# Macaron transformer block: two feed-forwards around gated two-branch attention

A Trainium2 kernel in raw Bass, and a series of changes to it. Each change is traced through the code, then its result is given.

The kernel runs a gated feed-forward, a two-branch attention mixer with a top-k index, and a second feed-forward, all on one core. Weights stream through a ring of `RING` slots: the sync queue loads them, ACT makes `w_high`, DVE makes the remainder `w_low`, and PE forms three products per block into `pair_a` and `pair_b`. Activations are transposed by PE into `turn` (or `att_turn`), then split by ACT (`part_high`) and DVE (`part_low`) into `h_high`, `h_low` and their like. Attention runs inside a loop over `XN` head groups, four jobs per trip, with its logits, transposes and value products placed between the weight units. Counted semaphores such as `units_done`, `turned_low`, `logits_biased` and `y_ready` carry all ordering between the engines.

## The inputs

The reference program's inputs, by name, type and shape:

~~~text
x: float32 [1, 256, 2048]
norm_ffn1: float32 [1, 2048]
w1_ffn1: float32 [1, 2048, 5504]
w3_ffn1: float32 [1, 2048, 5504]
w2_ffn1: float32 [1, 5504, 2048]
norm_mix: float32 [1, 2048]
w_in: float32 [1, 2048, 7888]
q_norm_a: float32 [1, 64]
k_norm_a: float32 [1, 64]
sinks_a: float32 [1, 16]
q_norm_b: float32 [1, 64]
k_norm_b: float32 [1, 64]
rel_bias: float32 [32, 32]
w_branch_a: float32 [1, 1024, 2048]
w_branch_b: float32 [1, 1024, 2048]
w_out: float32 [1, 2048, 2048]
norm_ffn2: float32 [1, 2048]
w1_ffn2: float32 [1, 2048, 5504]
w3_ffn2: float32 [1, 2048, 5504]
w2_ffn2: float32 [1, 5504, 2048]
~~~

## The kernel

This version passes the check below. Parts that the changes do not touch are left out, as marked.

~~~python
import concourse.bass as bass
from concourse import mybir
from contextlib import ExitStack
def macaron_block(nc, t, out):
    f32 = mybir.dt.float32
    f32r = mybir.dt.float32r
    ALU = mybir.AluOpType
    ACT = mybir.ActivationFunctionType
    AX = mybir.AxisListType
    P = 128
    S, D = t["x"].shape
    F = t["w1_ffn1"].shape[1]
    M = S // P
    N = 512
    KD = D // P
    KF = F // P
    XN = D // N
    FN = F // N
    TAIL = F - FN * N
    PAIR = 2
    RING = 4
    EPS = 1e-6
    HD = 64
    HEADS, KV, GROUP = 16, 4, 4
    IDX = 16
    TOPK = 64
    QA, KA, VA, QB, KB, VB, QI, KI, WI, GATES = 0, 1024, 1280, 1536, 2560, 2624, 2688, 3712, 3776, 3792
    HEAD_COLS = [KB, KB + 2 * N, KB + N]
    SHORT = GATES - HEAD_COLS[1]
    IN_CHUNKS = 8 + 2 * XN
    IN_UNITS = KD // PAIR
    MASKED = -1e30
    TAKEN = -3e38
    REL = 384
    JOBS = [("a", 0), ("a", 1), ("b", 0), ("b", 1)]
    FIRST_JOB = 3
    FIRST_HEAD = 3
    PER_GATE_STEPS = 25
    UP_UNITS = 2 * KD // PAIR
    DOWN_UNITS = (KF + 1) // PAIR
    UP1 = 0
    DOWN1 = UP1 + (FN + 1) * UP_UNITS
    IN = DOWN1 + XN * DOWN_UNITS
    BRANCH = IN + IN_CHUNKS * IN_UNITS
    OUT = BRANCH + XN * IN_UNITS
    UP2 = OUT + XN * IN_UNITS
    DOWN2 = UP2 + (FN + 1) * UP_UNITS
    ALL_UNITS = DOWN2 + XN * DOWN_UNITS
    UP1_BEFORE = 2
    TURN_UP1 = XN - 1
    TURN_DOWN1 = TURN_UP1 + FN + 1
    TURN_IN = TURN_DOWN1 + XN
    TURN_BRANCH = TURN_IN + XN
    TURN_OUT = TURN_BRANCH + XN
    DIRECT = 3
    TURN_UP2 = TURN_OUT + XN
    TURN_DOWN2 = TURN_UP2 + FN + 1
    def in_pairs(w):
        return w.rearrange("(u k p) n -> u p k n", k=PAIR, p=P)
    with ExitStack() as ctx:
        def sb(name, shape, dt=f32):
            return ctx.enter_context(nc.sbuf_tensor(name, shape, dt))
        def pb(name, shape):
            return ctx.enter_context(nc.psum_tensor(name, shape, f32))
        def sem(name):
            return ctx.enter_context(nc.semaphore(name))
# ... lines 67 to 96 left out
        G_BYTES = (KF + 1) * S * 4
        MIXER = 2 * KD * S * 4
        TEMPS = MIXER + M * 2 * D * 4
# ... lines 100 to 102 left out
        def at(name, shape, offset, dt=f32):
            return nc.alloc_sbuf_tensor_at(name, shape, dt, offset=region + offset)
# ... lines 105 to 129 left out
        bias_dram = nc.dram_tensor("bias_dram", (P, 2 * HEADS, S), f32, kind="Internal").ap()
        line_dram = nc.dram_tensor("line_dram", (32, REL), f32, kind="Internal").ap()
# ... lines 132 to 139 left out
        low_ready = sem("low_ready")
        units_done = sem("units_done")
        consts_in = sem("consts_in")
        ident_in = sem("ident_in")
        gain_in = sem("gain_in")
        first_gain_in = sem("first_gain_in")
        x_in = [sem(f"x_in{i}") for i in range(XN)]
        x_ready = sem("x_ready")
        x_squared = sem("x_squared")
        small_done = sem("small_done")
        rstd_ready = sem("rstd_ready")
        silu_ready = sem("silu_ready")
        pending_ready = sem("pending_ready")
# ... lines 153 to 194 left out
        def place(base, c, per, u):
            return (base + u) % RING, c * (per // RING) + (base // RING + u // RING)
        def count(base, c, per, u):
            return c * per + (base + u + 1)
        @block.sync
        def _(sp):
            def load(view, col, cols, base, c, per, u, first=False):
                slot, _ = place(base, 0, per, u)
                behind = count(base, c, per, u) - RING
# ... lines 204 to 211 left out
            def load_x(n):
                sp.dma_start(x_sb[:, :, n * N:(n + 1) * N],
                             t["x"].rearrange("(m p) d -> p m d", p=P)[:, :, n * N:(n + 1) * N]).then_inc(x_in[n], 16)
# ... lines 215 to 223 left out
            def load_down(w2, base, n, col, half):
                for u in range(DOWN_UNITS):
                    k0 = u * PAIR * P
                    k1 = min(F, k0 + PAIR * P)
                    load(w2[k0:k1, :].rearrange("(k p) n -> p k n", p=P), col, N, base, n,
                         2 * DOWN_UNITS, half * DOWN_UNITS + u)
# ... lines 230 to 238 left out
            def load_chunk(w, col, base, c, per, u0):
                for u in range(IN_UNITS):
                    load(w[u], col, N, base, c, per, u0 + u)
# ... lines 242 to 260 left out
        def _(act):
            def weights_high(base, c, per, u, k=PAIR, first=False):
                slot, filled = place(base, c, per, u)
                act.wait_ge(raw_landed[slot], filled * 16 + 16)
                if not first:
                    act.wait_ge(units_done, count(base, c, per, u) - RING)
                nc.scalar.activation(w_high[:, slot, 0:k], w_raw[:, slot, 0:k], ACT.Copy).then_inc(high_ready, 1)
            def settle():
                act.sem_inc(settled, 1)
            def part_high(dst, number, src=turn):
                act.wait_ge(turned, number + 1)
                settle()
                nc.scalar.activation(dst, src[:], ACT.Copy).then_inc(turned_high, 1)
            def square(n, number):
                act.wait_ge(x_ready, number + 1)
                act.wait_ge(x_squared, XN + number)
                for m in range(M):
                    last = nc.scalar.activation(silu[:, m, :], x_sb[:, m, bass.ds(n * N, N)], ACT.Square,
                                                accum_out=ssq[:, m, bass.ds(n, 1)])
                last.then_inc(x_squared, 1)
            def silu_of_chunk(base, c, done, cols, turn0):
                act.wait_ge(units_done, count(base, c, UP_UNITS, UP_UNITS // 2 - 1))
                act.wait_ge(rstd_ready, done)
                act.wait_ge(pending_ready, c + turn0)
                for m in range(M):
                    last = nc.scalar.activation(silu[:, m, 0:cols], pair_a[:, m, 0:cols], ACT.Silu,
                                                scale=rstd[:, m:m + 1])
                last.then_inc(silu_ready, 1)
            def ffn(up, down, turn_up, turn_down, done, x0, direct, final):
                with act.Fori(0, FN) as c:
                    for b in range(2, UP_UNITS + 2):
                        weights_high(up, c, UP_UNITS, b + RING)
                        if b == UP_UNITS // 2 - 1:
                            silu_of_chunk(up, c, done, N, turn_up + 1 - direct)
                    if not final:
                        act.wait_ge(line_saved, 16)
                    part_high(g_high[:, bass.ds(c * 4, 4), :], c + (turn_up + 1))
                for b in range(2, UP_UNITS + 2):
                    weights_high(up, FN, UP_UNITS, b + RING)
                    if b == UP_UNITS // 2 - 1:
                        silu_of_chunk(up, FN, done, TAIL, turn_up + 1 - direct)
                part_high(g_high[:, FN * 4:FN * 4 + 4, :], turn_down)
                for n in range(XN):
                    for b in range(2, DOWN_UNITS + 2):
                        v = n * DOWN_UNITS + b + RING
                        if down + v >= ALL_UNITS:
                            continue
                        weights_high(down, 0, 2, v, k=1 if v < XN * DOWN_UNITS and v % DOWN_UNITS == DOWN_UNITS - 1 else PAIR)
                        if b == DOWN_UNITS - 1:
                            pass
                        if b == DOWN_UNITS - 1 and not final:
                            square(n, x0 + n)
                    if not final:
                        part_high(h_high[:, 4 * n:4 * n + 4, :], turn_down + 1 + n)
                    else:
                        act.wait_ge(x_ready, x0 + n + 1)
                        act.dma_start(out.rearrange("(m p) d -> p m d", p=P)[:, :, n * N:(n + 1) * N],
                                      x_sb[:, :, n * N:(n + 1) * N]).then_inc(out_done, 16)
            act.dma_start(ident[:], t["ident"]).then_inc(ident_in, 16)
            act.sem_inc(silu_ready, 1)
            for u in range(RING):
                weights_high(UP1, 0, UP_UNITS, u, first=True)
                if u < XN - 1:
                    part_high(h_high[:, 4 * u:4 * u + 4, :], u)
            for b in range(UP1_BEFORE):
                weights_high(UP1, 0, UP_UNITS, b + RING)
            part_high(h_high[:, KD - 4:KD, :], XN - 1)
            for n in range(XN):
                act.wait_ge(x_in[n], 16)
                if n:
                    act.wait_ge(x_squared, n)
                for m in range(M):
                    last = nc.scalar.activation(silu[:, m, :], x_sb[:, m, n * N:(n + 1) * N], ACT.Square,
                                                accum_out=ssq[:, m, n:n + 1])
                last.then_inc(x_squared, 1)
            act.wait_ge(line_made, 1)
            nc.scalar.activation(line[:], att[0:32, 0:REL], ACT.Copy).then_inc(line_copied, 1)
            ffn(UP1, DOWN1, TURN_UP1, TURN_DOWN1, 1, 0, 0, False)
            def columns(s, cols, col, done):
                act.wait_ge(units_done, done)
                act.wait_ge(rstd_ready, 2)
                settle()
                pair = pair_b if s % 2 else pair_a
                for m in range(M):
                    last = nc.scalar.activation(proj[:, m, bass.ds(col, cols)], pair[:, m, 0:cols], ACT.Copy,
                                                scale=rstd[:, m:m + 1])
                last.then_inc(columns_out, 1)
            def gate_columns(s, col, done):
                act.wait_ge(units_done, done)
                settle()
                pair = pair_b if s % 2 else pair_a
                for m in range(M):
                    last = nc.scalar.activation(gates[:, m, bass.ds(col, N)], pair[:, m, :], ACT.Tanh,
                                                scale=rstd_half[:, m:m + 1])
                last.then_inc(columns_out, 1)
            for s in range(3):
                for b in range(2 if s == 0 else 0, IN_UNITS):
                    weights_high(IN, 0, IN_UNITS, s * IN_UNITS + b + RING)
                    if s == 2 and b == 6:
                        act.wait_ge(gains_ready, 1)
                        act.wait_ge(heads_turned, 1)
                        nc.scalar.activation(kt_i[:], att[:, 0:S], ACT.Copy)
                        nc.scalar.activation(kt_b[:], att[:, N:N + S], ACT.Copy, scale=gains[:, 3:4]).then_inc(idx_keys_ready, 1)
                columns(s, SHORT if s == 1 else N, HEAD_COLS[s], IN + (s + 1) * IN_UNITS)
            act.sem_inc(idx_relu, 2)
            with act.Fori(0, 2) as j:
                for b in range(2 * IN_UNITS):
                    weights_high(IN + 3 * IN_UNITS, j, 2 * IN_UNITS, b + RING)
                    if b == FIRST_HEAD - 1:
                        act.wait_ge(idx_q_turned, j + 1)
                        nc.scalar.activation(qt_i, turn[:], ACT.Copy).then_inc(idx_q_ready, 1)
                    if FIRST_HEAD <= b < FIRST_HEAD + 8:
                        h = b - FIRST_HEAD
# ... lines 374 to 382 left out
            columns(7, N, 4 * N, IN + 8 * IN_UNITS)
            def exps(i, job, kind, m):
                k = S if m else P
                buf = job % 2
# ... lines 387 to 393 left out
            with act.Fori(0, XN) as i:
                for b in range(2 * IN_UNITS):
# ... lines 396 to 399 left out
                    if b == FIRST_JOB - 1:
                        act.wait_ge(qk_a_turned, i + 1)
                        nc.scalar.activation(qt_a[:], turn[:, 0:2, :], ACT.Copy, scale=gains[:, 0:1])
                        nc.scalar.activation(kt_a[:], turn[:, 2, :], ACT.Copy, scale=gains[:, 1:2]).then_inc(qk_ready, 1)
                    if b == FIRST_JOB + 4:
                        act.wait_ge(heads_turned, i + 2)
                        nc.scalar.activation(qt_b[:], turn[:, 0:2, :], ACT.Copy, scale=gains[:, 2:3]).then_inc(qk_ready, 1)
                    for job, (kind, m) in enumerate(JOBS):
                        if b == FIRST_JOB + 3 * job + 2:
                            blocks = GROUP * (2 if m else 1)
                            act.wait_ge(probs_turned, i * 4 + (job + 2))
                            nc.scalar.activation(probs_t[:, 0:blocks * P], turn_flat[:, 0:blocks * P],
                                                 ACT.Copy).then_inc(probs_t_ready, 1)
                    if b % IN_UNITS == IN_UNITS - 1:
                        half = b // IN_UNITS
# ... lines 415 to 439 left out
        def _(dve):
            class Steps:
                def __init__(self, base=0):
                    self.base, self.k = base, 0
                @property
                def n(self):
                    return self.base + self.k
                def step(self, instruction):
                    self.k += 1
                    instruction.then_inc(small_done, 1)
                    dve.wait_ge(small_done, self.n)
            small = Steps()
            def rsqrt(y, v, tmp, steps):
                i32 = mybir.dt.int32
                steps.step(nc.vector.tensor_scalar(y.bitcast(i32), v.bitcast(i32), 1, None, ALU.logical_shift_right))
                steps.step(nc.vector.tensor_scalar(y.bitcast(i32), y.bitcast(i32), -1.0, float(0x5f3759df), ALU.mult, ALU.add))
                for _ in range(3):
                    steps.step(nc.vector.tensor_tensor(tmp, y, y, ALU.mult))
                    steps.step(nc.vector.scalar_tensor_tensor(tmp, tmp, -0.5, v, ALU.mult, ALU.mult))
                    steps.step(nc.vector.scalar_tensor_tensor(y, tmp, 1.5, y, ALU.add, ALU.mult))
            def weights_low(base, c, per, u, k=PAIR):
                slot, _ = place(base, c, per, u)
                dve.wait_ge(high_ready, count(base, c, per, u))
                nc.vector.tensor_tensor(w_low[:, slot, 0:k], w_raw[:, slot, 0:k], w_high[:, slot, 0:k].bitcast(f32),
                                        ALU.subtract).then_inc(low_ready, 1)
            def part_low(dst, high, number, src=turn):
                dve.wait_ge(turned_high, number + 1)
                nc.vector.tensor_tensor(dst, src[:], high.bitcast(f32), ALU.subtract).then_inc(turned_low, 1)
            def head_norms(buf, ss, v, r, count_heads, steps):
                n = M * count_heads
                steps.step(nc.vector.tensor_reduce(ss[:, 0:n], head_squares[:, 0:n * HD].rearrange("p (h d) -> p h d", d=HD),
                                                   AX.X, ALU.add))
                steps.step(nc.vector.tensor_scalar(v[:, 0:n], ss[:, 0:n], 1.0 / HD, EPS, ALU.mult, ALU.add))
                rsqrt(r[:, 0:n], v[:, 0:n], ss[:, 0:n], steps)
                return nc.vector.tensor_tensor(buf, buf, r[:, 0:n].rearrange("p (m h) -> p m h", m=M).unsqueeze(3)
                                               .to_broadcast([P, M, count_heads, HD]), ALU.mult)
            def norm_factor(number):
                dve.wait_ge(x_squared, number * XN)
                small.step(nc.vector.tensor_reduce(mean[:], ssq[:], AX.X, ALU.add))
                small.step(nc.vector.tensor_scalar(mean[:], mean[:], 1.0 / D, EPS, ALU.mult, ALU.add))
                rsqrt(rstd[:], mean[:], root[:], small)
                nc.vector.tensor_scalar(rstd_half[:], rstd[:], 0.5, None, ALU.mult).then_inc(rstd_ready, 1)
            def gate(base, c, silus, lo, turn0):
                dve.wait_ge(units_done, count(base, c, UP_UNITS, UP_UNITS - 1))
                dve.wait_ge(silu_ready, c + (silus + 2))
                dve.wait_ge(turned, c + (turn0 + 1))
# ... lines 486 to 489 left out
            def gained(n, blocks_turned, gains_in):
                if gains_in == 1 and n == 0:
                    dve.wait_ge(first_gain_in, 16)
                else:
                    dve.wait_ge(gain_in, 16 * gains_in)
                if blocks_turned:
                    dve.wait_ge(turned, blocks_turned)
                for m in range(M):
                    last = nc.vector.tensor_tensor(pending[:, m, :], x_sb[:, m, n * N:(n + 1) * N],
                                                   gain[:, n * N:(n + 1) * N], ALU.mult)
                last.then_inc(pending_ready, 1)
            def add_to_x(n, factor, done, pair, x_before, blocks_turned=0, gains_in=None):
                dve.wait_ge(units_done, done)
                for m in range(M):
# ... lines 504 to 509 left out
            def ffn(up, down, turn_up, turn_down, silus, final):
                with dve.Fori(0, FN) as c:
                    for b in range(2, UP_UNITS + 2):
                        weights_low(up, c, UP_UNITS, b + RING)
                        if b == UP_UNITS - 1:
                            gate(up, c, silus, 0, turn_up)
                    part_low(g_low[:, bass.ds(c * 4, 4), :], g_high[:, bass.ds(c * 4, 4), :], c + (turn_up + 1))
                for b in range(2, UP_UNITS + 2):
                    weights_low(up, FN, UP_UNITS, b + RING)
                    if b == UP_UNITS - 1:
                        gate(up, FN, silus, N - TAIL, turn_up)
                part_low(g_low[:, FN * 4:FN * 4 + 4, :], g_high[:, FN * 4:FN * 4 + 4, :], turn_down)
                for n in range(XN):
                    for b in range(2, DOWN_UNITS + 2):
                        v = n * DOWN_UNITS + b + RING
                        if down + v < ALL_UNITS:
                            weights_low(down, 0, 2, v, k=1 if v < XN * DOWN_UNITS and v % DOWN_UNITS == DOWN_UNITS - 1 else PAIR)
                        if b == DOWN_UNITS - 1:
                            add_to_x(n, 0.5, down + (n + 1) * DOWN_UNITS, pair_b if n % 2 else pair_a, n,
                                     turn_down + 1 + n, None if final else 2)
                    if not final:
                        part_low(h_low[:, 4 * n:4 * n + 4, :], h_high[:, 4 * n:4 * n + 4, :], turn_down + 1 + n)
            for n in range(XN):
                dve.wait_ge(x_in[n], 16)
                gained(n, n, 1)
                weights_low(UP1, 0, UP_UNITS, n)
                if n < XN - 1:
                    part_low(h_low[:, 4 * n:4 * n + 4, :], h_high[:, 4 * n:4 * n + 4, :], n)
            for b in range(UP1_BEFORE):
                weights_low(UP1, 0, UP_UNITS, b + RING)
            part_low(h_low[:, KD - 4:KD, :], h_high[:, KD - 4:KD, :], XN - 1)
            norm_factor(1)
            ffn(UP1, DOWN1, TURN_UP1, TURN_DOWN1, 0, False)
            norm_factor(2)
            dve.wait_ge(consts_in, 16 * 11)
            for s in range(3):
                for b in range(2 if s == 0 else 0, IN_UNITS):
                    weights_low(IN, 0, IN_UNITS, s * IN_UNITS + b + RING)
                    if s == 2 and b == 2:
                        dve.wait_ge(idx_staged, 1)
                        head_norms(heads[:, :, 2:4, :], head_sq, head_var, head_rstd, 2, small).then_inc(idx_keys_normed, 1)
                        small.step(nc.vector.memset(score[:], 0.0))
                        small.step(nc.vector.tensor_scalar(wi_sb[:], proj[:, :, WI:WI + IDX], float(IDX * HD) ** -0.5, None, ALU.mult))
# ... lines 553 to 576 left out
            def rounds_at(b):
                early = TOPK // 8 - (IN_UNITS - 2)
                return 2 if b < early else 1 if b < IN_UNITS - 2 else 0
            assert sum(rounds_at(b) for b in range(IN_UNITS)) == TOPK // 8
            for m in range(M):
                part = slice(0, P) if m == 0 else slice(P, REL)
                small.step(nc.vector.tensor_tensor(work[:, part], score[:, part], mask_b[:, P:S] if m == 0 else mask_b[:], ALU.add))
            for b in range(IN_UNITS):
                weights_low(IN, 0, IN_UNITS, 7 * IN_UNITS + b + RING)
                for _ in range(rounds_at(b)):
                    for m in range(M):
                        part = slice(0, P) if m == 0 else slice(P, REL)
                        small.step(nc.vector.max(best[:, m, :], work[:, part]))
                        small.step(nc.vector.match_replace(work[:, part], best[:, m, :], work[:, part], TAKEN))
            nc.vector.tensor_scalar(work[:], work[:], TAKEN, MASKED, ALU.not_equal, ALU.mult).then_inc(selected, 1)
            after = small.n
            per = PER_GATE_STEPS
            with dve.Fori(0, XN) as i:
                steps = Steps(i * per + after)
                def bias_and_top(job, kind, m):
                    k = S if m else P
                    buf = job % 2
                    lg = logits[:, 0:GROUP * k].rearrange("p (r k) -> p r k", k=k)
                    products = att[:].rearrange("p (odd n) -> p odd n", odd=2)[:, :, 0:2 * k].rearrange("p odd (r k) -> p odd r k", k=k)
                    if kind == "a":
                        bias = bias_a[:] if m else bias_a[:, :, P:S]
                        dve.wait_ge(bias_a_ready, i + 1)
                    else:
                        bias = bias_b[:] if m else bias_b0[:]
                        dve.wait_ge(bias_b_ready, i + 1)
                    dve.wait_ge(logits_made, i * 4 + (job + 1))
                    dve.wait_ge(probs_turned, i * 4 + (job + 1))
                    nc.vector.tensor_tensor(lg.rearrange("p (r odd) k -> p odd r k", odd=2), products,
                                            bias.rearrange("p (r odd) k -> p odd r k", odd=2), ALU.add).then_inc(logits_biased, 1)
                    dve.wait_ge(logits_biased, i * 4 + (job + 5))
                    steps.step(nc.vector.tensor_reduce(top_logit[:], lg, AX.X, ALU.max))
                    if kind == "a":
                        s4 = sinks[:, bass.ds(i * GROUP, GROUP)]
                        steps.step(nc.vector.tensor_tensor(top_logit[:], top_logit[:], s4, ALU.max))
                        nc.vector.tensor_tensor(sink_gap[:, buf, :], s4, top_logit[:], ALU.subtract)
                    nc.vector.tensor_scalar(neg_top[:, buf, :], top_logit[:], -1.0, None, ALU.mult).then_inc(top_ready, 1)
                def divide(job, kind, m):
                    buf = job % 2
                    dve.wait_ge(probs_ready, i * 4 + (job + 1))
                    if kind == "a":
                        steps.step(nc.vector.tensor_tensor(den_all[:], den[:, buf, :], sink_exp[:, buf, :], ALU.add))
                        steps.step(nc.vector.reciprocal(den_all[:], den_all[:]))
                    else:
                        steps.step(nc.vector.reciprocal(den_all[:], den[:, buf, :]))
                    dve.wait_ge(values_made, i * 4 + (job + 1))
                    dst = proj[:, m, bass.ds(i * (GROUP * HD) + (QA if kind == "a" else QB), GROUP * HD)]
                    nc.vector.tensor_tensor(dst.rearrange("p (r d) -> p r d", d=HD),
                                            turn_flat[:, 0:GROUP * HD].rearrange("p (r d) -> p r d", d=HD),
                                            den_all[:].unsqueeze(2).to_broadcast([P, GROUP, HD]), ALU.mult).then_inc(y_ready, 1)
                for b in range(2 * IN_UNITS):
                    if b == 0:
                        dve.wait_ge(heads_staged, i + 1)
                        head_norms(heads[:], head_sq, head_var, head_rstd, 10, steps).then_inc(heads_normed, 1)
                    for job, (kind, m) in enumerate(JOBS):
                        if b == FIRST_JOB + 3 * job:
                            bias_and_top(job, kind, m)
                    weights_low(IN + 8 * IN_UNITS, i, 2 * IN_UNITS, b + RING)
                    for job, (kind, m) in enumerate(JOBS):
                        if b == FIRST_JOB + 3 * job + 3:
                            divide(job, kind, m)
            assert steps.k == PER_GATE_STEPS, steps.k
            small = Steps(after + XN * steps.k)
            def merge_a(n):
                dve.wait_ge(units_done, BRANCH + n * IN_UNITS + IN_UNITS // 2)
                for m in range(M):
                    last = nc.vector.scalar_tensor_tensor(silu[:, m, :], gates[:, m, n * N:(n + 1) * N], 1.0,
                                                          pair_a[:, m, :], ALU.add, ALU.mult)
                last.then_inc(merged_a, 1)
            def merge_b(n):
                dve.wait_ge(units_done, BRANCH + (n + 1) * IN_UNITS)
                dve.wait_ge(turned, TURN_BRANCH + n + 1)
                for m in range(M):
                    last = nc.vector.scalar_tensor_tensor(pending[:, m, :], gates[:, m, D + n * N:D + (n + 1) * N], 1.0,
                                                          pair_b[:, m, :], ALU.add, ALU.mult)
                small.step(last)
                dve.wait_ge(merged_a, n + 2)
                nc.vector.tensor_tensor(pending[:], pending[:], silu[:], ALU.add).then_inc(pending_ready, 1)
            dve.sem_inc(merged_a, 1)
            for n in range(XN):
# ... lines 661 to 687 left out
        def _(pool):
            def load_gain(name):
                g = t[name]
                pool.dma_start(gain[:], g.partition_broadcast(P)).then_inc(gain_in, 16)
            def const(dst, src, signal=consts_in):
                pool.dma_start(dst, src).then_inc(signal, 16)
            pool.dma_start(gain[:, 0:N], t["norm_ffn1"][0:N].partition_broadcast(P)).then_inc(first_gain_in, 16)
            pool.dma_start(gain[:, N:D], t["norm_ffn1"][N:D].partition_broadcast(P)).then_inc(gain_in, 16)
# ... lines 696 to 717 left out
            def load_bias(dst, head, signal):
                pool.dma_start(dst[:], bias_dram[:, bass.ds(head, GROUP), :]).then_inc(signal, 16)
            def over_heads(mask):
                return mask.unsqueeze(1).to_broadcast([P, GROUP, mask.shape[-1]])
# ... lines 722 to 766 left out
        def _(pe):
            def turn_pending(number, wait_free=True, direct=0):
                pe.wait_ge(pending_ready, number + (1 - direct))
                if wait_free:
                    pe.wait_ge(turned_low, number)
                for k in range(N // P):
                    for m in range(M):
                        last = nc.tensor.transpose(turn[:, k, m * P:(m + 1) * P], pending[:, m, k * P:(k + 1) * P], ident[:])
                last.then_inc(turned, 1)
            def product(pair, high, low, k, slot, j, lo, first, last_k):
                for m in range(M):
                    for i, (a, w) in enumerate(((high, w_high), (high, w_low), (low, w_high))):
                        last = nc.tensor.matmul(pair[:, m, 0:N - lo], a[:, k, m * P:(m + 1) * P], w[:, slot, j, lo:N],
                                                start=first and i == 0, stop=last_k and i == 2)
                return last
            def unit(base, c, per, u, pair, high, low, k0, kn, lo, first, last_k):
                slot, _ = place(base, 0, per, u)
                pe.wait_ge(low_ready, count(base, c, per, u))
                for j in range(kn):
                    last = product(pair, high, low, k0 + j, slot, j, lo, first and j == 0, last_k and j == kn - 1)
                last.then_inc(units_done, 1)
            def up_chunk(base, c, lo, silus, turn0, direct=0, first=False):
                half = UP_UNITS // 2
                pe.wait_ge(silu_ready, c + (silus + 1))
                for u in range(UP_UNITS):
                    if u == 0 and not first:
                        pe.wait_ge(turned_low, turn0)
                    if first and u % 2 == 0 and u < 2 * XN:
                        pe.wait_ge(turned_low, u // 2 + 1)
                    if u == 6:
                        pe.wait_ge(turned_low, turn0 + 1)
                    unit(base, c, UP_UNITS, u, pair_a if u < half else pair_b, h_high, h_low,
                         (u % half) * PAIR, PAIR, lo, u % half == 0, u % half == half - 1)
                    if first:
                        first_up_turns(u)
                    elif u == 1:
                        turn_pending(c + turn0, direct=direct)
            def down_chunk(base, n, half, turn0):
                if half == 0:
                    pe.wait_ge(silu_ready, base_silus[base])
                for u in range(DOWN_UNITS):
                    if u == 0:
                        pe.wait_ge(turned_low, turn0)
                    if u == DOWN_UNITS - 2:
                        pe.wait_ge(turned_low, turn0 + 1)
                    kn = min(PAIR, KF - u * PAIR)
                    unit(base, n, 2 * DOWN_UNITS, half * DOWN_UNITS + u, pair_b if half else pair_a, g_high, g_low,
                         u * PAIR, kn, 0, u == 0, u == DOWN_UNITS - 1)
                    if u == 1:
                        if base == DOWN2 and (half or n):
                            continue
                        turn_pending(n * 2 + (turn0 + half), direct=DIRECT if base == DOWN2 else 0)
            base_silus = {DOWN1: FN + 2, DOWN2: 2 * FN + 3}
            def first_up_turns(u):
                if u in (0, 1):
                    turn_pending(u + 1)
                if u == UP1_BEFORE:
                    turn_pending(XN - 1)
                if u == 3:
                    pe.wait_ge(table_in, 32)
                    nc.tensor.matmul(att[0:32, 0:REL], table[:], onehot[:], start=True, stop=True).then_inc(line_made, 1)
            pe.wait_ge(ident_in, 16)
            turn_pending(0, False)
            up_chunk(UP1, 0, 0, 0, TURN_UP1, first=True)
            with pe.Fori(1, FN) as c:
                up_chunk(UP1, c, 0, 0, TURN_UP1)
            up_chunk(UP1, FN, N - TAIL, 0, TURN_UP1)
            with pe.Fori(0, XN // 2) as n:
                for half in range(2):
                    down_chunk(DOWN1, n, half, TURN_DOWN1)
            def in_chunk(s, base, c, per, u0, columns_read, cols=N, after_unit=lambda b: None):
                if columns_read is not None:
                    pe.wait_ge(columns_out, columns_read)
                for u in range(IN_UNITS):
                    if u == 6 and s == 0:
                        pe.wait_ge(turned_low, TURN_IN + 1)
                    unit(base, c, per, u0 + u, pair_b if s % 2 else pair_a, h_high, h_low, u * PAIR, PAIR, N - cols,
                         u == 0, u == IN_UNITS - 1)
                    after_unit(u)
            def turn_block(dst, src):
                return nc.tensor.transpose(dst, src, ident[:])
            pe.wait_ge(turned_low, TURN_IN)
            def turn_index_keys(b):
                if b == 6:
                    pe.wait_ge(idx_keys_normed, 1)
                    for m in range(M):
                        turn_block(att[:, m * P:(m + 1) * P], heads[:, m, 0:2, :].rearrange("p h d -> p (h d)"))
                        last = turn_block(att[:, N + m * P:N + (m + 1) * P], heads[:, m, 2:4, :].rearrange("p h d -> p (h d)"))
                    last.then_inc(heads_turned, 1)
# ... lines 856 to 858 left out
            with pe.Fori(0, 2) as j:
                def index_stage(b):
# ... lines 861 to 866 left out
                    if FIRST_HEAD <= b < FIRST_HEAD + 8:
# ... lines 868 to 874 left out
                        nc.tensor.matmul(att[:, col + P:col + REL], qt_i[rows, h // 2, P:S], kt_i[rows, :],
                                         start=True, stop=True).then_inc(idx_logits, 1)
                for half in range(2):
                    in_chunk(3 + half, IN + 3 * IN_UNITS, j, 2 * IN_UNITS, half * IN_UNITS, j * 2 + (half + 2),
# ... lines 879 to 881 left out
            with pe.Fori(0, XN) as i:
                def make_logits(job, kind, m):
                    k = S if m else P
                    qt, kt = (qt_a, kt_a) if kind == "a" else (qt_b, kt_b)
                    pe.wait_ge(qk_ready, i * 2 + (1 if kind == "a" else 2))
                    pe.wait_ge(logits_biased, i * 4 + (job + 4))
                    for r in range(GROUP):
                        rows = slice((r % 2) * HD, (r % 2) * HD + HD)
                        col = (r % 2) * N + (r // 2) * k
                        last = nc.tensor.matmul(att[:, col:col + k], qt[rows, r // 2, m * P:(m + 1) * P],
                                                kt[rows, 0:k], start=True, stop=True)
                    last.then_inc(logits_made, 1)
                def turn_probs(job, kind, m):
                    tiles = 2 if m else 1
                    pe.wait_ge(probs_ready, i * 4 + (job + 1))
                    for blk in range(GROUP * tiles):
                        last = turn_block(turn_flat[:, blk * P:(blk + 1) * P], logits[:, blk * P:(blk + 1) * P])
                    last.then_inc(probs_turned, 1)
                def make_values(job, kind, m):
                    tiles = 2 if m else 1
                    pe.wait_ge(probs_t_ready, i * 4 + (job + 1))
                    for r in range(GROUP):
                        for k in range(tiles):
                            v = proj[:, k, bass.ds(i * HD + VA, HD)] if kind == "a" else proj[:, k, VB:VB + HD]
                            blk = r * tiles + k
                            last = nc.tensor.matmul(turn_flat[:, r * HD:(r + 1) * HD], probs_t[:, blk * P:(blk + 1) * P], v,
                                                    start=k == 0, stop=k == tiles - 1)
                    last.then_inc(values_made, 1)
                def attention_stage(b):
                    if b == FIRST_JOB - 1:
                        pe.wait_ge(heads_normed, i + 1)
                        pe.wait_ge(y_ready, i * 4 + 1)
                        for pair in range(3):
                            for m in range(M):
                                last = turn_block(turn[:, pair, m * P:(m + 1) * P],
                                                  heads[:, m, 2 * pair:2 * pair + 2, :].rearrange("p h d -> p (h d)"))
                        last.then_inc(qk_a_turned, 1)
                    for job, (kind, m) in enumerate(JOBS):
                        if b == FIRST_JOB + 3 * job + 2:
                            pe.wait_ge(y_ready, i * 4 + (job + 1))
                            pe.wait_ge(qk_ready, i * 2 + (2 if job else 1))
                            turn_probs(job, kind, m)
                        if b == FIRST_JOB + 3 * job + 3:
                            make_values(job, kind, m)
                        if b == FIRST_JOB + 3 * job:
                            make_logits(job, kind, m)
                    if b == FIRST_JOB + 4:
                        pe.wait_ge(y_ready, i * 4 + 2)
                        for pair in range(3, 5):
                            for m in range(M):
                                last = turn_block(turn[:, pair - 3, m * P:(m + 1) * P],
                                                  heads[:, m, 2 * pair:2 * pair + 2, :].rearrange("p h d -> p (h d)"))
                        last.then_inc(heads_turned, 1)
                for half in range(2):
                    in_chunk(half, IN + 8 * IN_UNITS, i, 2 * IN_UNITS, half * IN_UNITS, i * 2 + (half + 7),
                             after_unit=lambda b, half=half: attention_stage(half * IN_UNITS + b))
            def branch_chunk(n, turns):
                pe.wait_ge(merged_a, n + 1)
                for u in range(IN_UNITS):
                    half = IN_UNITS // 2
                    if isinstance(n, int):
                        pe.wait_ge(turned_low, TURN_BRANCH - 3 + u // 2 + 1)
                    unit(BRANCH, n, IN_UNITS, u, pair_a if u < half else pair_b, h_high, h_low,
                         u * PAIR, PAIR, 0, u % half == 0, u % half == half - 1)
                    turns(u)
            def turn_y(block):
                dst = turn
                if block == 0:
                    dst = att_turn
                    pe.wait_ge(logits_biased, 4 * XN + 4)
                    pe.wait_ge(y_ready, 4 * XN - 1)
                elif block == 1:
                    pe.wait_ge(y_ready, 4 * XN + 1)
                else:
                    pe.wait_ge(turned_low, TURN_BRANCH - 3 + block)
                col = (QA, QA + N, QB)[block]
                for k in range(N // P):
                    for m in range(M):
                        last = turn_block(dst[:, k, m * P:(m + 1) * P], proj[:, m, col + k * P:col + (k + 1) * P])
                last.then_inc(turned, 1)
            def first_turns(u):
                if u == 1:
                    turn_y(2)
                if u == 3:
                    turn_pending(TURN_BRANCH, direct=DIRECT)
            turn_y(0)
            turn_y(1)
            pe.wait_ge(columns_out, IN_CHUNKS)
            branch_chunk(0, first_turns)
            with pe.Fori(1, XN) as n:
                branch_chunk(n, lambda u: turn_pending(n + TURN_BRANCH, direct=DIRECT) if u == 1 else None)
            with pe.Fori(0, XN // 2) as n:
                for half in range(2):
                    for u in range(IN_UNITS):
                        if u == 0:
                            pe.wait_ge(turned_low, TURN_OUT)
                        if u == 6:
                            pe.wait_ge(turned_low, TURN_OUT + 1)
                        unit(OUT, n, 2 * IN_UNITS, half * IN_UNITS + u, pair_b if half else pair_a, m_high, m_low,
                             u * PAIR, PAIR, 0, u == 0, u == IN_UNITS - 1)
# ... lines 982 to 989 left out
def kernel(x, norm_ffn1, w1_ffn1, w3_ffn1, w2_ffn1, norm_mix, w_in, q_norm_a, k_norm_a,
# ... lines 991 to 995 left out
    REL = 384
# ... lines 997 to 1014 left out
    for name, a in given.items():
        a = np.ascontiguousarray(a)
        arrays["in_" + name] = a
        t[name] = nc.dram_tensor("in_" + name, a.shape, mybir.dt.from_np(a.dtype), kind="ExternalInput").ap()
    out = nc.dram_tensor("out", x.shape[1:], mybir.dt.float32, kind="ExternalOutput").ap()
# ... lines 1020 to 1023 left out
~~~

## The check

Each version is built for the chip and then run in the instruction-level simulator with its race detector on. The run must end, and the outputs must be finite and agree with the reference within bounds. A version can fail by a data race (a PSUM bank conflict among them), a semaphore race, a deadlock, NaN or inf, wrong values, a read of memory that it has not written, or a refusal by the build. The simulator fills memory that was never written with NaN and refuses most reads of bytes that still belong to an earlier tile.

## Change 1, to the kernel above

This one passes the check and is taken as given; some later changes start from it.

~~~diff
--- before.py
+++ after.py
@@ -444,10 +444,14 @@
                 @property
                 def n(self):
                     return self.base + self.k
-                def step(self, instruction):
+                def issue(self, instruction):
                     self.k += 1
                     instruction.then_inc(small_done, 1)
-                    dve.wait_ge(small_done, self.n)
+                def wait_but(self, left):
+                    dve.wait_ge(small_done, self.n - left)
+                def step(self, instruction):
+                    self.issue(instruction)
+                    self.wait_but(0)
             small = Steps()
             def rsqrt(y, v, tmp, steps):
                 i32 = mybir.dt.int32
@@ -584,10 +588,14 @@
             for b in range(IN_UNITS):
                 weights_low(IN, 0, IN_UNITS, 7 * IN_UNITS + b + RING)
                 for _ in range(rounds_at(b)):
+                    parts = (slice(0, P), slice(P, REL))
                     for m in range(M):
-                        part = slice(0, P) if m == 0 else slice(P, REL)
-                        small.step(nc.vector.max(best[:, m, :], work[:, part]))
-                        small.step(nc.vector.match_replace(work[:, part], best[:, m, :], work[:, part], TAKEN))
+                        small.wait_but(1)
+                        small.issue(nc.vector.max(best[:, m, :], work[:, parts[m]]))
+                    for m in range(M):
+                        small.wait_but(1)
+                        small.issue(nc.vector.match_replace(work[:, parts[m]], best[:, m, :], work[:, parts[m]], TAKEN))
+            small.wait_but(0)
             nc.vector.tensor_scalar(work[:], work[:], TAKEN, MASKED, ALU.not_equal, ALU.mult).then_inc(selected, 1)
             after = small.n
             per = PER_GATE_STEPS
@@ -632,13 +640,12 @@
                     if b == 0:
                         dve.wait_ge(heads_staged, i + 1)
                         head_norms(heads[:], head_sq, head_var, head_rstd, 10, steps).then_inc(heads_normed, 1)
-                    for job, (kind, m) in enumerate(JOBS):
-                        if b == FIRST_JOB + 3 * job:
-                            bias_and_top(job, kind, m)
                     weights_low(IN + 8 * IN_UNITS, i, 2 * IN_UNITS, b + RING)
                     for job, (kind, m) in enumerate(JOBS):
                         if b == FIRST_JOB + 3 * job + 3:
                             divide(job, kind, m)
+                        if b == FIRST_JOB + 3 * job:
+                            bias_and_top(job, kind, m)
             assert steps.k == PER_GATE_STEPS, steps.k
             small = Steps(after + XN * steps.k)
             def merge_a(n):
~~~

## Change 2, on top of change 1

~~~diff
--- before.py
+++ after.py
@@ -403,7 +403,7 @@
                         nc.scalar.activation(kt_a[:], turn[:, 2, :], ACT.Copy, scale=gains[:, 1:2]).then_inc(qk_ready, 1)
                     if b == FIRST_JOB + 4:
                         act.wait_ge(heads_turned, i + 2)
-                        nc.scalar.activation(qt_b[:], turn[:, 0:2, :], ACT.Copy, scale=gains[:, 2:3]).then_inc(qk_ready, 1)
+                        nc.scalar.activation(qt_b[:], att_turn[:, 0:2, :], ACT.Copy, scale=gains[:, 2:3]).then_inc(qk_ready, 1)
                     for job, (kind, m) in enumerate(JOBS):
                         if b == FIRST_JOB + 3 * job + 2:
                             blocks = GROUP * (2 if m else 1)
@@ -625,6 +625,7 @@
                     nc.vector.tensor_scalar(neg_top[:, buf, :], top_logit[:], -1.0, None, ALU.mult).then_inc(top_ready, 1)
                 def divide(job, kind, m):
                     buf = job % 2
+                    dve.wait_ge(y_ready, i * 4 + (job + 1))
                     dve.wait_ge(probs_ready, i * 4 + (job + 1))
                     if kind == "a":
                         steps.step(nc.vector.tensor_tensor(den_all[:], den[:, buf, :], sink_exp[:, buf, :], ALU.add))
@@ -640,12 +641,13 @@
                     if b == 0:
                         dve.wait_ge(heads_staged, i + 1)
                         head_norms(heads[:], head_sq, head_var, head_rstd, 10, steps).then_inc(heads_normed, 1)
-                    weights_low(IN + 8 * IN_UNITS, i, 2 * IN_UNITS, b + RING)
+                    for job, (kind, m) in enumerate(JOBS):
+                        if b == FIRST_JOB + 3 * job:
+                            bias_and_top(job, kind, m)
                     for job, (kind, m) in enumerate(JOBS):
                         if b == FIRST_JOB + 3 * job + 3:
                             divide(job, kind, m)
-                        if b == FIRST_JOB + 3 * job:
-                            bias_and_top(job, kind, m)
+                    weights_low(IN + 8 * IN_UNITS, i, 2 * IN_UNITS, b + RING)
             assert steps.k == PER_GATE_STEPS, steps.k
             small = Steps(after + XN * steps.k)
             def merge_a(n):
~~~

This change makes ACT copy `qt_b` from `att_turn`, adds a `y_ready` wait to `divide`, and runs `bias_and_top` and `divide` ahead of `weights_low`. Two things are to be checked: whether the `y_ready` count awaited in `divide` is always reached, and whether `att_turn` holds the transposed `heads` pairs that `qt_b` needs when `heads_turned` lets ACT read it.

`divide` now opens with `dve.wait_ge(y_ready, i * 4 + (job + 1))`. On PE, `turn_probs` for the same job stands behind `pe.wait_ge(y_ready, i * 4 + (job + 1))`, the same count, and `make_values` follows it one step later to raise the `values_made` that `divide` already awaited. After a first count of 1, which PE's step 2 of the first trip already awaits in the passing version, the increments come from earlier `divide` calls, which are ahead on DVE's own queue. The new wait therefore asks for nothing that was not needed before, and it is met.

At `b == FIRST_JOB + 4`, step 7, PE still writes pairs 3 and 4 of `heads` to `turn[:, pair - 3, m * P:(m + 1) * P]` and then raises `heads_turned`. ACT passes its wait for `i + 2` and copies `att_turn[:, 0:2, :]`. `turn_y(0)` guards its `att_turn` writes with `logits_biased`, the count of DVE's reads of `att`, so `att_turn` lies over `att`.

What stands there is the output of `make_logits` for job 1, issued at step 6: raw branch-a logits. They become `qt_b`, and jobs 2 and 3 multiply them by `kt_b`. The branch-b scores are finite and wrong.

Verdict: it gives wrong values.

Result: the version gave wrong values.

~~~text
output 0 (1, 256, 2048): relative error 5.919e-01 (under 2e-2 is asked for); farthest at (0, 247, 1315): -0.6686238646507263 for 3.5562191009521484
~~~

## Change 3, on top of change 1

~~~diff
--- before.py
+++ after.py
@@ -403,7 +403,7 @@
                         nc.scalar.activation(kt_a[:], turn[:, 2, :], ACT.Copy, scale=gains[:, 1:2]).then_inc(qk_ready, 1)
                     if b == FIRST_JOB + 4:
                         act.wait_ge(heads_turned, i + 2)
-                        nc.scalar.activation(qt_b[:], turn[:, 0:2, :], ACT.Copy, scale=gains[:, 2:3]).then_inc(qk_ready, 1)
+                        nc.scalar.activation(qt_b[:], att_turn[:, 0:2, :], ACT.Copy, scale=gains[:, 2:3]).then_inc(qk_ready, 1)
                     for job, (kind, m) in enumerate(JOBS):
                         if b == FIRST_JOB + 3 * job + 2:
                             blocks = GROUP * (2 if m else 1)
@@ -625,6 +625,7 @@
                     nc.vector.tensor_scalar(neg_top[:, buf, :], top_logit[:], -1.0, None, ALU.mult).then_inc(top_ready, 1)
                 def divide(job, kind, m):
                     buf = job % 2
+                    dve.wait_ge(y_ready, i * 4 + (job + 1))
                     dve.wait_ge(probs_ready, i * 4 + (job + 1))
                     if kind == "a":
                         steps.step(nc.vector.tensor_tensor(den_all[:], den[:, buf, :], sink_exp[:, buf, :], ALU.add))
@@ -640,12 +641,13 @@
                     if b == 0:
                         dve.wait_ge(heads_staged, i + 1)
                         head_norms(heads[:], head_sq, head_var, head_rstd, 10, steps).then_inc(heads_normed, 1)
-                    weights_low(IN + 8 * IN_UNITS, i, 2 * IN_UNITS, b + RING)
+                    for job, (kind, m) in enumerate(JOBS):
+                        if b == FIRST_JOB + 3 * job:
+                            bias_and_top(job, kind, m)
                     for job, (kind, m) in enumerate(JOBS):
                         if b == FIRST_JOB + 3 * job + 3:
                             divide(job, kind, m)
-                        if b == FIRST_JOB + 3 * job:
-                            bias_and_top(job, kind, m)
+                    weights_low(IN + 8 * IN_UNITS, i, 2 * IN_UNITS, b + RING)
             assert steps.k == PER_GATE_STEPS, steps.k
             small = Steps(after + XN * steps.k)
             def merge_a(n):
@@ -933,10 +935,10 @@
                         if b == FIRST_JOB + 3 * job:
                             make_logits(job, kind, m)
                     if b == FIRST_JOB + 4:
-                        pe.wait_ge(y_ready, i * 4 + 2)
+                        pe.wait_ge(logits_biased, i * 4 + 6)
                         for pair in range(3, 5):
                             for m in range(M):
-                                last = turn_block(turn[:, pair - 3, m * P:(m + 1) * P],
+                                last = turn_block(att_turn[:, pair - 3, m * P:(m + 1) * P],
                                                   heads[:, m, 2 * pair:2 * pair + 2, :].rearrange("p h d -> p (h d)"))
                         last.then_inc(heads_turned, 1)
                 for half in range(2):
~~~

This change moves the `qt_b` transposes and copy from `turn` to `att_turn`, gates them on `logits_biased`, adds a `y_ready` wait to `divide`, and puts `weights_low` last. Two things are to be checked: whether `att` carries no unread logits or uncopied transposes when PE writes it, and whether DVE reaches the `logits_biased` count `i * 4 + 6` without waiting on work PE issues later.

`bias_and_top` raises `logits_biased` once per job and then waits for its own count, `i * 4 + (job + 5)`. Job 1 gives 4i + 6, so PE's wait at step 7 means that the add has read what `make_logits` wrote for job 1 at step 6. The next writer of `att` is `make_logits` for job 2 at step 9, behind `qk_ready` at 2i + 2. That trip's second `qk_ready` increment is ACT's copy of `att_turn[:, 0:2, :]`, itself behind `heads_turned`. Slots `pair - 3` are 0 and 1, so the copy takes both transposes before they are overwritten.

In DVE's step 6, job 1's `bias_and_top` stands first. It needs `logits_made` 4i + 2 from PE step 6, `probs_turned` 4i + 2 from PE step 5, and a `bias_a_ready` count that job 0 already passed. Unit 7's `w_low` came from DVE step 3. Nothing behind PE's new wait is needed.

`divide` waits for the previous `divide`'s `y_ready`, the multiply that reads `den_all`, before writing `den_all` again; that increment is earlier on its own queue, and the first call's count of 1 is one that PE's step 2 of the first trip already awaits in the passing version.

Verdict: it passes the check.

Result: the version passed the check.

## Change 4, on top of change 3

~~~diff
--- before.py
+++ after.py
@@ -34,6 +34,7 @@
     REL = 384
     JOBS = [("a", 0), ("a", 1), ("b", 0), ("b", 1)]
     FIRST_JOB = 3
+    WARM_UP = 3
     FIRST_HEAD = 3
     PER_GATE_STEPS = 25
     UP_UNITS = 2 * KD // PAIR
@@ -46,7 +47,6 @@
     UP2 = OUT + XN * IN_UNITS
     DOWN2 = UP2 + (FN + 1) * UP_UNITS
     ALL_UNITS = DOWN2 + XN * DOWN_UNITS
-    UP1_BEFORE = 2
     TURN_UP1 = XN - 1
     TURN_DOWN1 = TURN_UP1 + FN + 1
     TURN_IN = TURN_DOWN1 + XN
@@ -143,6 +143,8 @@
         ident_in = sem("ident_in")
         gain_in = sem("gain_in")
         first_gain_in = sem("first_gain_in")
+        zeros_made = sem("zeros_made")
+        warmed_up = sem("warmed_up")
         x_in = [sem(f"x_in{i}") for i in range(XN)]
         x_ready = sem("x_ready")
         x_squared = sem("x_squared")
@@ -318,14 +320,7 @@
                                       x_sb[:, :, n * N:(n + 1) * N]).then_inc(out_done, 16)
             act.dma_start(ident[:], t["ident"]).then_inc(ident_in, 16)
             act.sem_inc(silu_ready, 1)
-            for u in range(RING):
-                weights_high(UP1, 0, UP_UNITS, u, first=True)
-                if u < XN - 1:
-                    part_high(h_high[:, 4 * u:4 * u + 4, :], u)
-            for b in range(UP1_BEFORE):
-                weights_high(UP1, 0, UP_UNITS, b + RING)
-            part_high(h_high[:, KD - 4:KD, :], XN - 1)
-            for n in range(XN):
+            def first_square(n):
                 act.wait_ge(x_in[n], 16)
                 if n:
                     act.wait_ge(x_squared, n)
@@ -333,6 +328,25 @@
                     last = nc.scalar.activation(silu[:, m, :], x_sb[:, m, n * N:(n + 1) * N], ACT.Square,
                                                 accum_out=ssq[:, m, n:n + 1])
                 last.then_inc(x_squared, 1)
+            def first_unit(u):
+                weights_high(UP1, 0, UP_UNITS, u, first=u < RING)
+            def first_part(n):
+                part_high(h_high[:, 4 * n:4 * n + 4, :], n)
+            first_unit(0)
+            first_part(0)
+            first_unit(1)
+            act.wait_ge(warmed_up, 2)
+            first_square(0)
+            first_unit(2)
+            first_square(1)
+            first_part(1)
+            first_unit(3)
+            first_square(2)
+            first_square(3)
+            first_unit(4)
+            first_part(2)
+            first_unit(5)
+            first_part(3)
             act.wait_ge(line_made, 1)
             nc.scalar.activation(line[:], att[0:32, 0:REL], ACT.Copy).then_inc(line_copied, 1)
             ffn(UP1, DOWN1, TURN_UP1, TURN_DOWN1, 1, 0, 0, False)
@@ -533,16 +547,29 @@
                                      turn_down + 1 + n, None if final else 2)
                     if not final:
                         part_low(h_low[:, 4 * n:4 * n + 4, :], h_high[:, 4 * n:4 * n + 4, :], turn_down + 1 + n)
-            for n in range(XN):
+            nc.vector.memset(silu[:], 0.0).then_inc(zeros_made, 1)
+            def first_gained(n):
                 dve.wait_ge(x_in[n], 16)
                 gained(n, n, 1)
-                weights_low(UP1, 0, UP_UNITS, n)
-                if n < XN - 1:
-                    part_low(h_low[:, 4 * n:4 * n + 4, :], h_high[:, 4 * n:4 * n + 4, :], n)
-            for b in range(UP1_BEFORE):
-                weights_low(UP1, 0, UP_UNITS, b + RING)
-            part_low(h_low[:, KD - 4:KD, :], h_high[:, KD - 4:KD, :], XN - 1)
+            def first_unit(u):
+                weights_low(UP1, 0, UP_UNITS, u)
+            def first_part(n):
+                part_low(h_low[:, 4 * n:4 * n + 4, :], h_high[:, 4 * n:4 * n + 4, :], n)
+            first_gained(0)
+            first_unit(0)
+            first_part(0)
+            first_unit(1)
+            first_gained(1)
+            first_unit(2)
+            first_part(1)
+            first_gained(2)
+            first_unit(3)
+            first_unit(4)
+            first_part(2)
+            first_gained(3)
+            first_unit(5)
             norm_factor(1)
+            first_part(3)
             ffn(UP1, DOWN1, TURN_UP1, TURN_DOWN1, 0, False)
             norm_factor(2)
             dve.wait_ge(consts_in, 16 * 11)
@@ -827,15 +854,21 @@
                         turn_pending(n * 2 + (turn0 + half), direct=DIRECT if base == DOWN2 else 0)
             base_silus = {DOWN1: FN + 2, DOWN2: 2 * FN + 3}
             def first_up_turns(u):
-                if u in (0, 1):
-                    turn_pending(u + 1)
-                if u == UP1_BEFORE:
-                    turn_pending(XN - 1)
+                if u in (0, 2, 4):
+                    turn_pending(u // 2 + 1)
                 if u == 3:
                     pe.wait_ge(table_in, 32)
                     nc.tensor.matmul(att[0:32, 0:REL], table[:], onehot[:], start=True, stop=True).then_inc(line_made, 1)
+            pe.wait_ge(zeros_made, 1)
+            def warm_up():
+                for _ in range(WARM_UP):
+                    last = nc.tensor.matmul(att[:, 0:N], silu[:, 0, 0:P], silu[:, 1, :], start=True, stop=True)
+                last.then_inc(warmed_up, 1)
+            warm_up()
             pe.wait_ge(ident_in, 16)
             turn_pending(0, False)
+            warm_up()
+            pe.sem_inc(warmed_up, 1)
             up_chunk(UP1, 0, 0, 0, TURN_UP1, first=True)
             with pe.Fori(1, FN) as c:
                 up_chunk(UP1, c, 0, 0, TURN_UP1)
@@ -928,7 +961,6 @@
                     for job, (kind, m) in enumerate(JOBS):
                         if b == FIRST_JOB + 3 * job + 2:
                             pe.wait_ge(y_ready, i * 4 + (job + 1))
-                            pe.wait_ge(qk_ready, i * 2 + (2 if job else 1))
                             turn_probs(job, kind, m)
                         if b == FIRST_JOB + 3 * job + 3:
                             make_values(job, kind, m)
~~~

This change adds zero-operand warm-up matmuls on `silu`, reorders the start-up work on ACT, DVE and PE, and drops the `qk_ready` wait before `turn_probs`. Two things are to be checked: whether `warmed_up` reaching 2 means that every warm-up read of `silu` has finished before `first_square(0)` writes it, and whether ACT has finished reading `turn` before `turn_probs` overwrites it.

`warmed_up` receives three increments: one on the last matmul of each `warm_up()`, and one from `pe.sem_inc(warmed_up, 1)` behind the second. ACT's `act.wait_ge(warmed_up, 2)` guards `first_square(0)`, which writes `silu[:, m, :]`, the operand of the warm-up matmuls. The PSUM page of the Trainium skill says that a sequencer-only increment waits for earlier instructions to be dispatched, not completed.

So the first group raises the count to 1, `pe.sem_inc` can raise it to 2 while the second group still reads `silu`, and ACT passes; the last matmul then makes it 3. In the other order that matmul makes it 2. Two different increments can meet one wait, and only one of them means that the reads are over: a semaphore race.

ACT's `qt_a` and `kt_a` copies from `turn` are covered by `qk_ready` 2i + 1, awaited in `make_logits` at step 3, ahead of `turn_probs` at step 5. `qt_b` is copied from `att_turn`, and `make_values` awaits each `probs_t_ready`. The dropped wait costs nothing; the failure is at `warmed_up`.

Verdict: it fails with a semaphore race.

Result: the version failed with a semaphore race.

~~~text
SemaphoreRace: Activation (I-1612) waits for semaphore $112 warmed_up >= 2, which can be met by PE (I-5173) (incremented it to 2) and also by PE (I-5174) (incremented it to 3): on hardware the wait may pass after either.
~~~

## Change 5, on top of change 3

~~~diff
--- before.py
+++ after.py
@@ -954,28 +954,21 @@
                          u * PAIR, PAIR, 0, u % half == 0, u % half == half - 1)
                     turns(u)
             def turn_y(block):
-                dst = turn
-                if block == 0:
-                    dst = att_turn
-                    pe.wait_ge(logits_biased, 4 * XN + 4)
-                    pe.wait_ge(y_ready, 4 * XN - 1)
-                elif block == 1:
-                    pe.wait_ge(y_ready, 4 * XN + 1)
-                else:
-                    pe.wait_ge(turned_low, TURN_BRANCH - 3 + block)
+                number = TURN_BRANCH - 3 + block
+                pe.wait_ge(turned_low, number)
                 col = (QA, QA + N, QB)[block]
                 for k in range(N // P):
                     for m in range(M):
-                        last = turn_block(dst[:, k, m * P:(m + 1) * P], proj[:, m, col + k * P:col + (k + 1) * P])
+                        last = turn_block(turn[:, k, m * P:(m + 1) * P], proj[:, m, col + k * P:col + (k + 1) * P])
                 last.then_inc(turned, 1)
             def first_turns(u):
-                if u == 1:
-                    turn_y(2)
+                if u in (0, 1):
+                    turn_y(u + 1)
                 if u == 3:
                     turn_pending(TURN_BRANCH, direct=DIRECT)
+            pe.wait_ge(y_ready, 4 * XN + 1)
+            pe.wait_ge(columns_out, IN_CHUNKS)
             turn_y(0)
-            turn_y(1)
-            pe.wait_ge(columns_out, IN_CHUNKS)
             branch_chunk(0, first_turns)
             with pe.Fori(1, XN) as n:
                 branch_chunk(n, lambda u: turn_pending(n + TURN_BRANCH, direct=DIRECT) if u == 1 else None)
~~~

This change sends all three `turn_y` blocks through `turn`, gates each on `turned_low`, and issues blocks 1 and 2 inside the first `branch_chunk`. Two things are to be checked: whether the `turned_low` waits keep each block in `turn` until it is consumed without stalling `branch_chunk`, and whether the `part_high` and `part_low` calls for block 0 read the buffer that `turn_y(0)` writes.

The three blocks wait for `turned_low` at `TURN_BRANCH` minus 3, 2 and 1. `part_low` raises that count once per block, so each block enters `turn` only after the one before it has been split. `branch_chunk(0, first_turns)` itself asks for `TURN_BRANCH` - 2 at `u` 0 and 1, and for `TURN_BRANCH` - 1 at `u` 2. `turn_y(1)` repeats a wait just passed, and `turn_y(2)` asks for what the next unit asks anyway. These counts hold.

`part_high` and `part_low` take their source as `src=turn`, an argument a call can replace. In the version it starts from, which passes, `turn_y(0)` puts block 0 only in `att_turn`, and `turn_y(1)` fills `turn` without waiting for block 0's split. Block 0's consumers therefore read `att_turn`. The diff edits PE lines only, so they still do.

PE now transposes block 0 into `turn`. The storage under `att_turn` is `att`, last written by `make_logits` for job 3 of the final trip. ACT and DVE split those raw logits into `h_high` and `h_low`, block 0 of y is lost when `turn_y(1)` overwrites `turn`, and the branch products are wrong.

Verdict: it gives wrong values.

Result: the version gave wrong values.

~~~text
output 0 (1, 256, 2048): relative error 7.788e+00 (under 2e-2 is asked for); farthest at (0, 208, 1059): -54.99995040893555 for 0.03508278727531433
~~~
